# Output projection with residual and LayerNorm: per-tile release of the accumulators, and the last half's normalisation shared among Vector, Scalar and GpSimd

A Trainium2 kernel in raw Bass, reviewed for correctness before it was run.

## The reference

~~~python
import math
import jax, jax.numpy as jnp
from jax import lax
import numpy as np
D_MODEL = 1024
BATCH = 1
SEQ = 1024
DEPTH = 2
RET_HEADS = 4
RET_DK = 128
RET_DV = 256
RET_CHUNK = 128
RET_THETA = 10000.0
DIL_HEADS = 8
DIL_HD = 64
DIL_PAIRS = ((128, 1), (512, 4), (2048, 16))
DIL_BLOCK = 128
ROPE_THETA = 500000.0
ROPE_DIMS = DIL_HD // 4
GDN_HEADS = 8
GDN_DK = 128
GDN_DV = 128
GDN_CHUNK = 64
GDN_CONV = 4
D_FF = 2816
FFN_CONV = 3
DN_ALPHA = (2.0 * DEPTH) ** 0.25
DN_BETA = (8.0 * DEPTH) ** -0.25
EPS = 1e-5
N_EVEN = (DEPTH + 1) // 2
N_ODD = DEPTH // 2
RET_QK_W = RET_HEADS * RET_DK
RET_V_W = RET_HEADS * RET_DV
DIL_W = DIL_HEADS * DIL_HD
EV_IN = 2 * RET_QK_W + 2 * RET_V_W + 3 * DIL_W
EV_MIX = RET_V_W + DIL_W
GDN_W = GDN_HEADS * GDN_DK
OD_IN = 4 * GDN_W + 2 * GDN_HEADS
kernel_name = "hybrid_retention_dilated_gdn_deepnorm"
F32 = jnp.float32
def _layernorm(x, g, b):
    xf = x.astype(F32)
    mu = jnp.mean(xf, -1, keepdims=True)
    var = jnp.mean(jnp.square(xf - mu), -1, keepdims=True)
    return ((xf - mu) * lax.rsqrt(var + EPS) * g.astype(F32) + b.astype(F32)).astype(x.dtype)
def _rms(xf):
    return xf * lax.rsqrt(jnp.mean(xf * xf, -1, keepdims=True) + EPS)
def _l2norm(xf):
    return xf * lax.rsqrt(jnp.sum(xf * xf, -1, keepdims=True) + 1e-6)
def _heads(t, n_heads):
    b, s, w = t.shape
    return t.reshape(b, s, n_heads, w // n_heads).transpose(0, 2, 1, 3)
def _merge(t):
    b, h, s, d = t.shape
    return t.transpose(0, 2, 1, 3).reshape(b, s, h * d)
def _rotary(x, positions, n_rot, theta):
    half = n_rot // 2
    inv = jnp.power(theta, -jnp.arange(half, dtype=F32) * 2.0 / n_rot)
    ang = positions.astype(F32)[:, None, :, None] * inv
    cos, sin = jnp.cos(ang), jnp.sin(ang)
    xf = x.astype(F32)
    x1, x2 = xf[..., :half], xf[..., half:n_rot]
    out = jnp.concatenate([x1 * cos - x2 * sin, x2 * cos + x1 * sin, xf[..., n_rot:]], -1)
    return out.astype(x.dtype)
def _causal_dwconv(x, w):
    k_w = w.shape[0]
    s = x.shape[1]
    xp = jnp.pad(x, ((0, 0), (k_w - 1, 0), (0, 0)))
    return sum(xp[:, j:j + s] * w[j] for j in range(k_w))
def _retention(q, k, v):
    b, h, s, dk = q.shape
    dv = v.shape[-1]
    c = RET_CHUNK
    n = s // c
    lg = jnp.log1p(-jnp.power(2.0, -5.0 - jnp.arange(h, dtype=F32)))
    idx = jnp.arange(c, dtype=F32)
    rel = idx[:, None] - idx[None, :]
    dmat = jnp.where(rel >= 0, jnp.exp(jnp.maximum(rel, 0.0) * lg[:, None, None]), 0.0)
    zeta = jnp.exp((c - 1 - idx) * lg[:, None])
    xi = jnp.exp((idx + 1) * lg[:, None])
    g_chunk = jnp.exp(c * lg)
    qc = q.reshape(b, h, n, c, dk)
    kc = k.reshape(b, h, n, c, dk)
    vc = v.reshape(b, h, n, c, dv)
    scores = jnp.einsum('bhnid,bhnjd->bhnij', qc, kc) * dmat[None, :, None]
    o_intra = jnp.einsum('bhnij,bhnje->bhnie', scores, vc)
    kv = jnp.einsum('bhnjd,bhnje->bhnde', kc * zeta[None, :, None, :, None], vc)
    def step(r_state, kv_n):
        return r_state * g_chunk[None, :, None, None] + kv_n, r_state
    _, r_prev = lax.scan(step, jnp.zeros((b, h, dk, dv), F32), jnp.moveaxis(kv, 2, 0))
    r_prev = jnp.moveaxis(r_prev, 0, 2)
    o_inter = jnp.einsum('bhnid,bhnde->bhnie', qc, r_prev) * xi[None, :, None, :, None]
    return (o_intra + o_inter).reshape(b, h, s, dv)
def _dilated_branch(q, k, v, window, dilation):
    b, h, s, hd = q.shape
    L = s // dilation
    wd = window // dilation
    qb_sz = DIL_BLOCK
    nb = -(-L // qb_sz)
    lp = nb * qb_sz
    def sub(t):
        t = t.reshape(b, h, L, dilation, hd).transpose(0, 1, 3, 2, 4)
        return jnp.pad(t, ((0, 0), (0, 0), (0, 0), (0, lp - L), (0, 0)))
    def band(t):
        tb = t.reshape(b, h, dilation, nb, qb_sz, hd)
        prev = jnp.pad(tb, ((0, 0), (0, 0), (0, 0), (1, 0), (0, 0), (0, 0)))[:, :, :, :nb]
        return jnp.concatenate([prev, tb], axis=4)
    qs = sub(q).reshape(b, h, dilation, nb, qb_sz, hd)
    kb = band(sub(k))
    vb = band(sub(v))
    qpos = jnp.arange(nb)[:, None] * qb_sz + jnp.arange(qb_sz)[None, :]
    kpos = jnp.arange(nb)[:, None] * qb_sz - qb_sz + jnp.arange(2 * qb_sz)[None, :]
    dist = qpos[:, :, None] - kpos[:, None, :]
    mask = (dist >= 0) & (dist <= wd) & (kpos[:, None, :] >= 0)
    sc = jnp.einsum('bhrnqd,bhrnkd->bhrnqk', qs, kb).astype(F32) * (hd ** -0.5)
    sc = jnp.where(mask, sc, -jnp.inf)
    m = jnp.max(sc, -1)
    p = jnp.exp(sc - m[..., None])
    l = jnp.sum(p, -1)
    o = jnp.einsum('bhrnqk,bhrnkd->bhrnqd', p, vb.astype(F32)) / l[..., None]
    def unsub(t):
        tail = t.shape[5:]
        t = t.reshape(b, h, dilation, lp, *tail)[:, :, :, :L]
        t = jnp.moveaxis(t, 2, 3)
        return t.reshape(b, h, s, *tail)
    return unsub(o), unsub(m), unsub(l)
def _dilated_attention(q, k, v):
    outs = [_dilated_branch(q, k, v, w, r) for (w, r) in DIL_PAIRS]
    m_all = jnp.stack([m for (_, m, _) in outs])
    m_max = jnp.max(m_all, 0)
    wts = jnp.stack([l * jnp.exp(m - m_max) for (_, m, l) in outs])
    o_all = jnp.stack([o for (o, _, _) in outs])
    return jnp.sum(wts[..., None] * o_all, 0) / jnp.sum(wts, 0)[..., None]
def _even_mixer(x, positions, w_in, w_out):
    hproj = x @ w_in
    sizes = (RET_QK_W, RET_QK_W, RET_V_W, RET_V_W, DIL_W, DIL_W, DIL_W)
    offs = [0]
    for sz in sizes:
        offs.append(offs[-1] + sz)
    qa, ka, va, ga, qb, kb, vb = [hproj[..., offs[i]:offs[i + 1]] for i in range(len(sizes))]
    qa = _rotary(_heads(qa, RET_HEADS), positions, RET_DK, RET_THETA).astype(F32)
    ka = _rotary(_heads(ka, RET_HEADS), positions, RET_DK, RET_THETA).astype(F32) * (RET_DK ** -0.5)
    ya = _rms(_retention(qa, ka, _heads(va, RET_HEADS).astype(F32)))
    ya = (_merge(ya) * jax.nn.silu(ga.astype(F32))).astype(x.dtype)
    qb = _rotary(_heads(qb, DIL_HEADS), positions, ROPE_DIMS, ROPE_THETA)
    kb = _rotary(_heads(kb, DIL_HEADS), positions, ROPE_DIMS, ROPE_THETA)
    yb = _merge(_dilated_attention(qb, kb, _heads(vb, DIL_HEADS))).astype(x.dtype)
    return jnp.concatenate([ya, yb], -1) @ w_out
def _gated_delta_rule(q, k, v, beta, g):
    b, h, s, dk = q.shape
    dv = v.shape[-1]
    c = GDN_CHUNK
    n = s // c
    ch = lambda t: t.reshape(b, h, n, c, *t.shape[3:])
    q, k, v, beta, g = ch(q), ch(k), ch(v), ch(beta), ch(g)
    gc = jnp.cumsum(g, -1)
    tri = jnp.tril(jnp.ones((c, c), bool))
    strict = jnp.tril(jnp.ones((c, c), bool), -1)
    diff = gc[..., :, None] - gc[..., None, :]
    decay = jnp.where(tri, jnp.exp(jnp.where(tri, diff, 0.0)), 0.0)
    kb = k * beta[..., None]
    a_mat = jnp.eye(c, dtype=F32) + jnp.where(strict, jnp.einsum('bhnid,bhnjd->bhnij', kb, k) * decay, 0.0)
    rhs = jnp.concatenate([v * beta[..., None], kb * jnp.exp(gc)[..., None]], -1)
    sol = lax.linalg.triangular_solve(a_mat, rhs, left_side=True, lower=True, unit_diagonal=True)
    u, w = sol[..., :dv], sol[..., dv:]
    attn = jnp.where(tri, jnp.einsum('bhnid,bhnjd->bhnij', q, k) * decay, 0.0)
    glast = gc[..., -1]
    k_dec = k * jnp.exp(glast[..., None] - gc)[..., None]
    q_dec = q * jnp.exp(gc)[..., None]
    def step(state, inp):
        qd_n, u_n, w_n, attn_n, kd_n, gl_n = inp
        v_new = u_n - jnp.einsum('bhcd,bhde->bhce', w_n, state)
        o_n = jnp.einsum('bhcd,bhde->bhce', qd_n, state) + jnp.einsum('bhij,bhje->bhie', attn_n, v_new)
        state = state * jnp.exp(gl_n)[..., None, None] + jnp.einsum('bhcd,bhce->bhde', kd_n, v_new)
        return state, o_n
    xs = tuple(jnp.moveaxis(t, 2, 0) for t in (q_dec, u, w, attn, k_dec, glast))
    _, o = lax.scan(step, jnp.zeros((b, h, dk, dv), F32), xs)
    return jnp.moveaxis(o, 0, 2).reshape(b, h, s, dv)
def _odd_mixer(x, w_in, conv_w, a_log, dt_bias, norm_w, w_out):
    hproj = x @ w_in
    qkv = jax.nn.silu(_causal_dwconv(hproj[..., :3 * GDN_W], conv_w))
    gate = hproj[..., 3 * GDN_W:4 * GDN_W]
    b_raw = hproj[..., 4 * GDN_W:4 * GDN_W + GDN_HEADS].astype(F32)
    a_raw = hproj[..., 4 * GDN_W + GDN_HEADS:].astype(F32)
    q = _l2norm(_heads(qkv[..., :GDN_W], GDN_HEADS).astype(F32)) * (GDN_DK ** -0.5)
    k = _l2norm(_heads(qkv[..., GDN_W:2 * GDN_W], GDN_HEADS).astype(F32))
    v = _heads(qkv[..., 2 * GDN_W:], GDN_HEADS).astype(F32)
    beta = jax.nn.sigmoid(b_raw).transpose(0, 2, 1)
    g = (-jnp.exp(a_log.astype(F32)) * jax.nn.softplus(a_raw + dt_bias.astype(F32))).transpose(0, 2, 1)
    o = _rms(_gated_delta_rule(q, k, v, beta, g)) * norm_w.astype(F32)
    o = (_merge(o) * jax.nn.silu(gate.astype(F32))).astype(x.dtype)
    return o @ w_out
def _conv_ffn(x, w_up, conv_w, conv_b, w_down):
    hproj = _causal_dwconv(x @ w_up, conv_w) + conv_b
    gate, val = hproj[..., :D_FF], hproj[..., D_FF:]
    return (jax.nn.silu(gate) * val) @ w_down
def setup_inputs(seed: int = 0) -> dict:
    key = jax.random.key(seed)
    ks = jax.random.split(key, 20)
    nrm = lambda kk, shape, scale: jax.random.normal(kk, shape, F32) * scale
    x = nrm(ks[0], (BATCH, SEQ, D_MODEL), 1.0)
    start = jax.random.randint(ks[1], (BATCH, 1), 0, 4096, dtype=jnp.int32)
    positions = start + jnp.arange(SEQ, dtype=jnp.int32)[None, :]
    ev_w_in = nrm(ks[2], (N_EVEN, D_MODEL, EV_IN), D_MODEL ** -0.5)
    ev_w_out = nrm(ks[3], (N_EVEN, EV_MIX, D_MODEL), EV_MIX ** -0.5 * DN_BETA)
    od_w_in = nrm(ks[4], (N_ODD, D_MODEL, OD_IN), D_MODEL ** -0.5)
    od_conv_w = nrm(ks[5], (N_ODD, GDN_CONV, 3 * GDN_W), GDN_CONV ** -0.5)
    od_a_log = jnp.log(jax.random.uniform(ks[6], (N_ODD, GDN_HEADS), F32, 1.0, 16.0))
    dt = jnp.exp(jax.random.uniform(ks[7], (N_ODD, GDN_HEADS), F32, math.log(1e-3), math.log(1e-1)))
    od_dt_bias = dt + jnp.log(-jnp.expm1(-dt))
    od_norm_w = 1.0 + nrm(ks[8], (N_ODD, GDN_DV), 0.02)
    od_w_out = nrm(ks[9], (N_ODD, GDN_W, D_MODEL), GDN_W ** -0.5 * DN_BETA)
    ffn_w_up = nrm(ks[10], (DEPTH, D_MODEL, 2 * D_FF), D_MODEL ** -0.5)
    ffn_conv_w = nrm(ks[11], (DEPTH, FFN_CONV, 2 * D_FF), FFN_CONV ** -0.5)
    ffn_conv_b = nrm(ks[12], (DEPTH, 2 * D_FF), 0.01)
    ffn_w_down = nrm(ks[13], (DEPTH, D_FF, D_MODEL), D_FF ** -0.5 * DN_BETA)
    ln1_g = 1.0 + nrm(ks[14], (DEPTH, D_MODEL), 0.02)
    ln1_b = nrm(ks[15], (DEPTH, D_MODEL), 0.01)
    ln2_g = 1.0 + nrm(ks[16], (DEPTH, D_MODEL), 0.02)
    ln2_b = nrm(ks[17], (DEPTH, D_MODEL), 0.01)
    return {"x": x, "positions": positions, "ev_w_in": ev_w_in, "ev_w_out": ev_w_out,
            "od_w_in": od_w_in, "od_conv_w": od_conv_w, "od_a_log": od_a_log,
            "od_dt_bias": od_dt_bias, "od_norm_w": od_norm_w, "od_w_out": od_w_out,
            "ffn_w_up": ffn_w_up, "ffn_conv_w": ffn_conv_w, "ffn_conv_b": ffn_conv_b,
            "ffn_w_down": ffn_w_down, "ln1_g": ln1_g, "ln1_b": ln1_b,
            "ln2_g": ln2_g, "ln2_b": ln2_b}
def reference(x, positions, ev_w_in, ev_w_out, od_w_in, od_conv_w, od_a_log, od_dt_bias,
              od_norm_w, od_w_out, ffn_w_up, ffn_conv_w, ffn_conv_b, ffn_w_down,
              ln1_g, ln1_b, ln2_g, ln2_b):
    for layer in range(DEPTH):
        j = layer // 2
        if layer % 2 == 0:
            mix = _even_mixer(x, positions, ev_w_in[j], ev_w_out[j])
        else:
            mix = _odd_mixer(x, od_w_in[j], od_conv_w[j], od_a_log[j], od_dt_bias[j],
                             od_norm_w[j], od_w_out[j])
        x = _layernorm(DN_ALPHA * x + mix, ln1_g[layer], ln1_b[layer])
        ffn = _conv_ffn(x, ffn_w_up[layer], ffn_conv_w[layer], ffn_conv_b[layer], ffn_w_down[layer])
        x = _layernorm(DN_ALPHA * x + ffn, ln2_g[layer], ln2_b[layer])
    return x
_drawn_inputs = setup_inputs
def setup_inputs(seed=0):
    import zlib
    import numpy as np
    out = dict(_drawn_inputs(seed))
    spreads = {}
    factors = {'od_norm_w': 24.525, 'ffn_conv_b': 8.0, 'ln1_b': 3.571, 'ln2_b': 3.768}
    for name, (base, spread) in spreads.items():
        noise = np.random.default_rng([zlib.crc32(name.encode()), seed]).standard_normal(out[name].shape)
        drawn = base * np.exp(spread * noise) if base else spread * noise
        out[name] = __import__('jax').numpy.asarray(drawn.astype(out[name].dtype))
    for name, factor in factors.items():
        out[name] = (out[name] * factor).astype(out[name].dtype)
    return out
~~~

## The kernel before

This version passed the check below.

Parts that the change does not touch are left out, as marked.

~~~python
from contextlib import ExitStack
import numpy as np
import concourse.bass as bass
import concourse.mybir as mybir
from concourse.alu_op_type import AluOpType as ALU
P = 128
SEQ = 1024
D = 1024
TT = SEQ // P
KD = D // P
NB = 512
HALF_T = TT // 2
HALF = SEQ // 2
RET_HEADS, RET_DK, RET_DV = 4, 128, 256
DIL_HEADS, DIL_HD = 8, 64
DIL_PAIRS = ((128, 1), (512, 4), (2048, 16))
ROPE_DIMS = DIL_HD // 4
EV_IN = 2 * RET_HEADS * RET_DK + 2 * RET_HEADS * RET_DV + 3 * DIL_HEADS * DIL_HD
EV_MIX = RET_HEADS * RET_DV + DIL_HEADS * DIL_HD
RET_IN = 2 * RET_HEADS * RET_DK + 2 * RET_HEADS * RET_DV
GDN_HEADS, GDN_DK, GDN_DV, GDN_CONV = 8, 128, 128, 4
GDN_W = GDN_HEADS * GDN_DK
D_FF = 2816
KF = D_FF // P
FFN_CONV = 3
DN_ALPHA = (2.0 * 2) ** 0.25
EPS = 1e-5
ACT = mybir.ActivationFunctionType
AX = mybir.AxisListType
# ... lines 30 to 33 left out
class Scope:
# ... lines 35 to 37 left out
    def sbuf(self, name, shape, dt=F32, side=None):
        return self.ctx.enter_context(self.nc.sbuf_tensor(f"{self.prefix}_{name}", shape, dt, side=side))
    def psum(self, name, shape, dt=F32):
        return self.ctx.enter_context(self.nc.psum_tensor(f"{self.prefix}_{name}", shape, dt))
    def sem(self, name):
        self.sems.append(self.nc.alloc_semaphore(name=f"{self.prefix}_{name}"))
# ... lines 44 to 50 left out
class Beside:
    def __init__(self, **steps):
        self.steps = steps
    def run(self, name, eng):
        if name in self.steps:
            self.steps[name](eng)
def project_tokens(nc, name, xhi, xlo, w, n_tiles, out, x_dram=None, beside=None):
    with ExitStack() as ctx:
# ... lines 59 to 61 left out
        w_lo = sc.sbuf("w_lo", [P, KD, NB], F32R)
        stage = sc.sbuf("stage", [P, 2, HALF_T, NB])
        acc = sc.psum("acc", [P, 2, HALF_T, NB])
        w_in = [sc.sem(f"w_in{s}") for s in range(2)]
        hi_ready = sc.sem("hi_ready")
# ... lines 67 to 71 left out
        KH = KD // 2
        if x_dram is not None:
            x_raw = sc.sbuf("x_raw", [P, KD, SEQ])
            x_in = [[sc.sem(f"x_in{h}_{k}") for k in range(KD)] for h in range(2)]
            x_hi_ready = sc.sem("x_hi_ready")
            x_lo_ready = sc.sem("x_lo_ready")
        other = beside(Scope(nc, ctx, f"{name}_beside"), [acc[:, 1, 0], acc[:, 1, 1]]) if beside else None
        def half(h):
            return slice(h * HALF, (h + 1) * HALF)
        block = ctx.enter_context(nc.Block())
        @block.sync
        def _(sp):
# ... lines 84 to 92 left out
            for s in range(2):
                load_w(0, s)
                if x_dram is not None:
                    for k in range(s * KH, (s + 1) * KH):
                        load_x(0, k)
            if x_dram is not None:
                for k in range(KD):
                    load_x(1, k)
# ... lines 101 to 104 left out
        def _(act):
# ... lines 106 to 119 left out
            def store_half(n, h):
                if h == 0:
                    act.wait_ge(half_done, n + 1)
                else:
                    act.wait_ge(w_used, KD * (n + 2))
                act.wait_ge(stored[h], 16 * n + 16)
# ... lines 126 to 129 left out
            if other:
                other.run("act_early", act)
            split_hi(0, x_dram is not None)
            if x_dram is not None:
                for k in range(KD):
                    split_x(1, k)
# ... lines 136 to 146 left out
        def _(dve):
# ... lines 148 to 158 left out
            if other:
                other.run("dve_early", dve)
            split_lo(0, x_dram is not None)
            if x_dram is not None:
                for k in range(KD):
                    split_x(1, k)
# ... lines 165 to 169 left out
        def _(pe):
            def products(n, first):
                for h in range(2):
                    if first and h == 1 and other:
                        other.run("pe_halfway", pe)
                    pe.wait_ge(acc_free, 2 * n + h + 1)
                    for k in range(KD):
                        if h == 0:
                            pe.wait_ge(lo_ready, KD * (n + 1) + k + 1)
                        if first and x_dram is not None:
                            pe.wait_ge(x_lo_ready, h * KD + k + 1)
                        for t in range(HALF_T):
                            tok = slice(h * HALF + t * P, h * HALF + (t + 1) * P)
                            pe.matmul(acc[:, h, t], xhi[:, k, tok], w_hi[:, k], start=(k == 0), stop=False)
# ... lines 184 to 186 left out
                        if h == 1:
                            mm.then_inc(w_used, 1)
                        if h == 0 and k == KD - 1:
                            mm.then_inc(half_done, 1)
                        if first and h == 0 and k == 1 and other:
                            other.run("pe_between", pe)
            pe.sem_inc(w_used, KD)
# ... lines 194 to 198 left out
def ffn_up(nc, name, xhi, xlo, w, taps_dram, h):
    with ExitStack() as ctx:
# ... lines 201 to 227 left out
        def _(pe):
            pe.sem_inc(prod_done, 4)
            with pe.Fori(0, KF // 2) as i:
                for s in range(2):
# ... lines 232 to 234 left out
                    for g in range(2):
                        for k in range(KD):
                            for ww, xx in ((w_hi, xhi), (w_hi, xlo), (w_lo, xhi)):
                                for hf in range(2):
                                    tok = slice(hf * HALF, (hf + 1) * HALF)
                                    mm = pe.matmul(acc[:, s, g, tok], ww[:, s, g, k], xx[:, k, tok],
                                                   start=(k == 0 and ww is w_hi and xx is xhi),
                                                   stop=(k == KD - 1 and ww is w_lo))
                        mm.then_inc(prod_done, 1)
        @block.scalar
        def _(act):
# ... lines 246 to 249 left out
            def last_tap(j, s):
                act.wait_ge(h_done, j + 1)
                for g in range(2):
                    act.wait_ge(prod_done, 2 * j + g + 5)
                    act.activation(conv[:, g], acc[:, s, g], ACT.Identity, bias=tap(j, g, FFN_CONV),
                                   scale=tap(j, g, FFN_CONV - 1)).then_inc(tap_done, 1)
                act.wait_ge(gate_done, 2 * j + 1)
                act.activation(conv[:, 0], conv[:, 0], ACT.Silu).then_inc(gate_done, 1)
# ... lines 258 to 267 left out
        def _(dve):
            dve.sem_inc(lo_ready, 1)
            dve.sem_inc(acc_free, 2)
            dve.sem_inc(h_done, 1)
            def split_lo(j, s):
                dve.wait_ge(hi_ready, j + 1)
                dve.tensor_tensor(w_lo[:, s], w_raw[:], f32(w_hi[:, s]), ALU.subtract).then_inc(lo_ready, 1)
            def other_taps(j, s):
                for g in range(2):
                    dve.wait_ge(tap_done, 2 * j + g + 1)
                    c = conv[:, g]
                    dve.scalar_tensor_tensor(out=c[:, 1:SEQ], in0=acc[:, s, g, 0:SEQ - 1], scalar=tap(j, g, 1),
                                             in1=c[:, 1:SEQ], op0=ALU.mult, op1=ALU.add).then_inc(tap_added, 1)
                    dve.wait_ge(tap_added, 2 * j + g + 1)
                    last = dve.scalar_tensor_tensor(out=c[:, 2:SEQ], in0=acc[:, s, g, 0:SEQ - 2],
                                                    scalar=tap(j, g, 0), in1=c[:, 2:SEQ],
                                                    op0=ALU.mult, op1=ALU.add)
                    last.then_inc(gate_done if g == 0 else acc_free, 1)
                dve.wait_ge(gate_done, 2 * j + 2)
                dve.wait_ge(acc_free, j + 3)
                dve.tensor_tensor(h[:, ds(j, 1), :].rearrange("p a t -> p (a t)"), conv[:, 0], conv[:, 1],
                                  ALU.mult).then_inc(h_done, 1)
            dve.wait_ge(taps_in, 16)
            split_lo(0, 0)
            with dve.Fori(0, KF // 2 - 1) as i:
                for s in range(2):
                    split_lo(2 * i + s + 1, 1 - s)
                    other_taps(2 * i + s, s)
            split_lo(KF - 1, 1)
            other_taps(KF - 2, 0)
            other_taps(KF - 1, 1)
def project_out(nc, name, a, k_tiles, w, resid, gain, bias, ident, out, hi=None, lo=None):
    with ExitStack() as ctx:
        sc = Scope(nc, ctx, name)
        w_raw = sc.sbuf("w_raw", [P, 2, D])
        w_hi = sc.sbuf("w_hi", [P, 2, D], F32R)
        w_lo = sc.sbuf("w_lo", [P, 2, D], F32R)
        a_hi = sc.sbuf("a_hi", [P, 2, HALF], F32R)
        a_lo = sc.sbuf("a_lo", [P, 2, HALF], F32R)
        y = sc.sbuf("y", [P, TT, D])
        gain_b = sc.sbuf("gain_b", [P, D])
        bias_b = sc.sbuf("bias_b", [P, D])
        stats = sc.sbuf("stats", [P, TT, 2, 6])
        mean_var = sc.sbuf("mean_var", [P, TT, 2])
        rstd = sc.sbuf("rstd", [P, TT, 1])
        power = sc.sbuf("power", [P, 1])
        acc = sc.psum("acc", [P, HALF_T, 2, NB])
        w_in = [sc.sem(f"w_in{s}") for s in range(2)]
        resid_in = sc.sem("resid_in")
        affine_in = sc.sem("affine_in")
        power_set = sc.sem("power_set")
        hi_ready = sc.sem("hi_ready")
        lo_ready = sc.sem("lo_ready")
        step_done = sc.sem("step_done")
        summed = sc.sem("summed")
        stats_done = sc.sem("stats_done")
        moments = sc.sem("moments")
        rstd_ready = sc.sem("rstd_ready")
        centred = sc.sem("centred")
        finished = sc.sem("finished")
        turned = sc.sem("turned")
        hi_copied = sc.sem("hi_copied")
        lo_copied = sc.sem("lo_copied")
        stored = sc.sem("stored")
        KP = k_tiles // 2
        PEELED = 8
        def sums(t):
            return acc[:, t % HALF_T].rearrange("p b n -> p (b n)")
        def turned_ps(t):
            return sums(t).rearrange("p (k t) -> p k t", t=P)
        block = ctx.enter_context(nc.Block())
        @block.sync
        def _(sp):
            def load(step, k, s):
                sp.wait_ge(lo_ready, 2 * step + 2)
                sp.dma_start(w_raw[:, s], w[ds(k, 1)].rearrange("a p n -> (a p) n")).then_inc(w_in[s], 16)
            load(0, 0, 0)
            load(1, 1, 1)
            for k in range(2, 6):
                load(k, k, k % 2)
                for t in (2 * k - 4, 2 * k - 3):
                    sp.dma_start(y[:, t], resid[t * P:(t + 1) * P, :]).then_inc(resid_in, 16)
            sp.dma_start(gain_b[:], gain.broadcast_to([P, D])).then_inc(affine_in, 16)
            sp.dma_start(bias_b[:], bias.broadcast_to([P, D])).then_inc(affine_in, 16)
            for hf in range(2):
                with sp.Fori(3 - 3 * hf, KP) as i:
                    for s in range(2):
                        load(hf * k_tiles + 2 * i + s, 2 * i + s, s)
            for t in range(TT):
                sp.wait_ge(finished, t + 1)
                sp.dma_start(out[t * P:(t + 1) * P, :], y[:, t]).then_inc(stored, 16)
            sp.wait_ge(stored, 16 * TT)
        @block.scalar
        def _(act):
            for hf in range(2):
                with act.Fori(0, KP) as i:
                    for s in range(2):
                        step = hf * k_tiles + 2 * i + s
                        act.wait_ge(step_done, step + 1)
                        act.copy(a_hi[:, s], a[:, ds(2 * i + s, 1), hf * HALF:(hf + 1) * HALF]
                                 .rearrange("p a t -> p (a t)")).then_inc(hi_ready, 1)
                        act.wait_ge(w_in[s], 16 * (hf * KP + i) + 16)
                        act.copy(w_hi[:, s], w_raw[:, s]).then_inc(hi_ready, 1)
            if hi is not None:
                for t in range(TT):
                    act.wait_ge(turned, t + 1)
                    act.copy(hi[:, :, t * P:(t + 1) * P], turned_ps(t)).then_inc(hi_copied, 1)
        @block.tensor
        def _(pe):
            pe.sem_inc(step_done, 2)
            def products(step, s, hf, first, last):
                pe.wait_ge(lo_ready, 2 * step + 6)
                for t in range(HALF_T):
                    if first and hf == 1:
                        pe.wait_ge(summed, t + 1)
                    tok = slice(t * P, (t + 1) * P)
                    for aa, ww in ((a_hi, w_hi), (a_hi, w_lo), (a_lo, w_hi)):
                        for n in range(2):
                            mm = pe.matmul(acc[:, t, n], aa[:, s, tok], ww[:, s, n * NB:(n + 1) * NB],
                                           start=(first and aa is a_hi and ww is w_hi),
                                           stop=(last and aa is a_lo))
                mm.then_inc(step_done, 1)
            for hf in range(2):
                base = hf * k_tiles
                products(base, 0, hf, True, False)
                products(base + 1, 1, hf, False, False)
                with pe.Fori(1, KP - 1) as i:
                    for s in range(2):
                        products(base + 2 * i + s, s, hf, False, False)
                products(base + k_tiles - 2, 0, hf, False, False)
                products(base + k_tiles - 1, 1, hf, False, True)
            if hi is not None:
                for t in range(TT):
                    pe.wait_ge(finished, t + 1)
                    if t < HALF_T:
                        pe.wait_ge(summed, HALF_T + t + 1)
                    else:
                        pe.wait_ge(lo_copied, t - HALF_T + 1)
                    for k in range(KD):
                        mm = pe.transpose(turned_ps(t)[:, k], y[:, t, k * P:(k + 1) * P], ident[:])
                    mm.then_inc(turned, 1)
        @block.vector
        def _(dve):
            dve.sem_inc(lo_ready, 4)
            dve.memset(power[:], -0.5).then_inc(power_set, 1)
            def split_lo(hf, k, s):
                step = hf * k_tiles + k
                dve.wait_ge(hi_ready, 2 * step + 1)
                dve.tensor_tensor(a_lo[:, s], a[:, ds(k, 1), hf * HALF:(hf + 1) * HALF].rearrange("p a t -> p (a t)"),
                                  f32(a_hi[:, s]), ALU.subtract).then_inc(lo_ready, 1)
                dve.wait_ge(hi_ready, 2 * step + 2)
                dve.tensor_tensor(w_lo[:, s], w_raw[:, s], f32(w_hi[:, s]), ALU.subtract).then_inc(lo_ready, 1)
            def add_resid(t):
                dve.scalar_tensor_tensor(out=y[:, t], in0=y[:, t], scalar=DN_ALPHA, in1=sums(t),
                                         op0=ALU.mult, op1=ALU.add).then_inc(summed, 1)
            def tile_moments(t):
                dve.wait_ge(summed, t + 1)
                for b in range(2):
                    dve.bn_stats(stats[:, t, b], y[:, t, b * NB:(b + 1) * NB]).then_inc(stats_done, 1)
                dve.wait_ge(stats_done, 2 * t + 2)
                dve.bn_aggr(mean_var[:, t], stats[:, t].rearrange("p b c -> p (b c)")).then_inc(moments, 1)
            def centre(t):
                dve.wait_ge(moments, t + 1)
                dve.scalar_tensor_tensor(out=y[:, t], in0=y[:, t], scalar=mean_var[:, t, 0:1], in1=gain_b[:],
                                         op0=ALU.subtract, op1=ALU.mult).then_inc(centred, 1)
            def finish(t):
                dve.wait_ge(centred, t + 1)
                dve.wait_ge(rstd_ready, 2 * t + 2)
                dve.scalar_tensor_tensor(out=y[:, t], in0=y[:, t], scalar=rstd[:, t], in1=bias_b[:],
                                         op0=ALU.mult, op1=ALU.add).then_inc(finished, 1)
            def turned_lo(t):
                if hi is not None:
                    tok = slice(t * P, (t + 1) * P)
                    dve.wait_ge(hi_copied, t + 1)
                    dve.tensor_tensor(lo[:, :, tok], turned_ps(t), f32(hi[:, :, tok]), ALU.subtract).then_inc(lo_copied, 1)
            with dve.Fori(0, KP) as i:
                for s in range(2):
                    split_lo(0, 2 * i + s, s)
            split_lo(1, 0, 0)
            dve.wait_ge(step_done, 2 + k_tiles)
            dve.wait_ge(resid_in, 16 * TT)
            dve.wait_ge(affine_in, 32)
            for t in range(HALF_T):
                add_resid(t)
            for k in range(1, PEELED):
                split_lo(1, k, k % 2)
                if k <= 2:
                    tile_moments(2 * k - 2)
                    tile_moments(2 * k - 1)
                elif k <= 2 + HALF_T:
                    centre(k - 3)
                    finish(k - 3)
            if KP > PEELED // 2:
                with dve.Fori(PEELED // 2, KP) as i:
                    for s in range(2):
                        split_lo(1, 2 * i + s, s)
            dve.wait_ge(step_done, 2 + 2 * k_tiles)
            add_resid(HALF_T)
            for t in range(HALF_T, TT):
                if t + 1 < TT:
                    add_resid(t + 1)
                tile_moments(t)
            for t in range(HALF_T, TT):
                centre(t)
                turned_lo(t - HALF_T)
                finish(t)
            for t in range(HALF_T, TT):
                turned_lo(t)
        @block.gpsimd
        def _(pool):
            pool.wait_ge(power_set, 1)
            for t in range(TT):
                pool.wait_ge(moments, t + 1)
                pool.tensor_scalar(rstd[:, t], mean_var[:, t, 1:2], EPS, None, ALU.add).then_inc(rstd_ready, 1)
                pool.wait_ge(rstd_ready, 2 * t + 1)
                pool.tensor_tensor(rstd[:, t], rstd[:, t], power[:], ALU.pow).then_inc(rstd_ready, 1)
ROT_A = RET_DK // 2
ROT_B = ROPE_DIMS // 2
ROT = ROT_A + ROT_B
TWO_PI_1 = 6.28125
TWO_PI_2 = float(np.array([np.float32(2 * np.pi - 6.28125)]).view(np.int32).__and__(-4096).view(np.float32)[0])
TWO_PI_3 = float(2 * np.pi - TWO_PI_1 - TWO_PI_2)
ROUND = 1.5 * 2.0 ** 23
def inverse_frequencies():
    def steps(theta, n_rot):
        half = np.arange(n_rot // 2, dtype=np.float32)
        return np.power(np.float32(theta), -half * np.float32(2) / np.float32(n_rot))
    return np.concatenate([steps(10000.0, RET_DK), steps(500000.0, ROPE_DIMS)])[None]
def rotary_tables(sc, positions, inv_freq, cos, sin):
    pos_i = sc.sbuf("pos_i", [P, TT], I32)
    pos = sc.sbuf("pos", [P, TT])
    inv = sc.sbuf("inv", [P, ROT])
    ang = sc.sbuf("ang", [P, TT, ROT])
    turns = sc.sbuf("turns", [P, TT, ROT])
    loaded = sc.sem("loaded")
    step = sc.sem("step")
    reduced = sc.sem("reduced")
    tables_done = sc.sem("tables_done")
    def loads(sp):
        sp.dma_start(pos_i[:], positions).then_inc(loaded, 16)
        sp.dma_start(inv[:], inv_freq.broadcast_to([P, ROT])).then_inc(loaded, 16)
    def reduce_angles(dve):
        count = [0]
        def then_wait(op):
            count[0] += 1
            op.then_inc(step, 1)
            dve.wait_ge(step, count[0])
        dve.wait_ge(loaded, 32)
        then_wait(dve.tensor_copy(pos[:], pos_i[:]))
        then_wait(dve.tensor_tensor(ang[:], pos[:].unsqueeze(2).broadcast_to([P, TT, ROT]),
                                    inv[:].unsqueeze(1).broadcast_to([P, TT, ROT]), ALU.mult))
        for table, quarter in ((sin, 0.0), (cos, 0.25)):
            then_wait(dve.tensor_scalar(turns[:], ang[:], 1.0 / (2 * np.pi), quarter, ALU.mult, ALU.add))
            then_wait(dve.tensor_scalar(turns[:], turns[:], ROUND, None, ALU.add))
            then_wait(dve.tensor_scalar(turns[:], turns[:], -ROUND, None, ALU.add))
            then_wait(dve.scalar_tensor_tensor(out=table[:], in0=turns[:], scalar=-TWO_PI_1, in1=ang[:],
                                               op0=ALU.mult, op1=ALU.add))
            then_wait(dve.scalar_tensor_tensor(out=table[:], in0=turns[:], scalar=-TWO_PI_2, in1=table[:],
                                               op0=ALU.mult, op1=ALU.add))
            then_wait(dve.scalar_tensor_tensor(out=table[:], in0=turns[:], scalar=-TWO_PI_3, in1=table[:],
                                               op0=ALU.mult, op1=ALU.add))
            then_wait(dve.tensor_scalar(table[:], table[:], quarter * 2 * np.pi, None, ALU.add))
# ... lines 530 to 540 left out
def retention_constants():
# ... lines 542 to 544 left out
    rel = idx[None, :] - idx[:, None]
    scale = RET_DK ** -0.5
    mask = np.where(rel[:, None, :] >= 0, np.exp(np.maximum(rel, 0)[:, None, :] * lg[None, :, None]), 0.0) * scale
    xi = np.exp((idx[:, None] + 1) * lg[None, :])
    zeta = np.exp((P - 1 - idx[:, None]) * lg[None, :]) * scale
    return mask.astype(np.float32), np.concatenate([xi, zeta], 1).astype(np.float32), [float(x) for x in np.exp(P * lg)]
def by_pairs(eng, body):
    with eng.Fori(0, TT // 2 - 1) as i:
        for s in range(2):
            body(2 * i + s, s, True)
    body(TT - 2, 0, True)
    body(TT - 1, 1, False)
def by_chunks(eng, body):
    body(0, 0, False, True, True)
    body(1, 1, True, True, True)
    with eng.Fori(1, TT // 2 - 1) as i:
        for s in range(2):
            body(2 * i + s, s, True, True, True)
    body(TT - 2, 0, True, True, False)
    body(TT - 1, 1, True, False, False)
def retention(nc, hp, mask_dram, factor_dram, chunk_decay, ident, cos, sin, a, dil_q, dil_k):
    H, W = RET_HEADS, RET_HEADS * RET_DK
    V0, G0, B0 = 2 * W, 2 * W + H * RET_DV, RET_IN
    NBH = 2 * DIL_HEADS
    with ExitStack() as ctx:
# ... lines 570 to 573 left out
        rot = sc.sbuf("rot", [P, 2, 2 * H, RET_DK])
        scaled = sc.sbuf("scaled", [P, 2 * H, RET_DK])
        prod = sc.sbuf("prod", [P, 4, 2 * H, ROT_A])
        prod_b = sc.sbuf("prod_b", [P, 4, NBH, ROT_B])
# ... lines 578 to 583 left out
        sumsq = sc.sbuf("sumsq", [P, 2, H])
        rstd = sc.sbuf("rstd", [P, 2, H])
        power = sc.sbuf("power", [P, H])
        eps = sc.sbuf("eps", [P, H])
# ... lines 588 to 642 left out
        def _(dve):
# ... lines 644 to 664 left out
            def output(n, s):
# ... lines 666 to 668 left out
                for h in range(H):
                    dve.scalar_tensor_tensor(out=y[:, h], in0=o_ps[:, h], scalar=rstd[:, s, h:h + 1],
                                             in1=gate[:, s, h], op0=ALU.mult, op1=ALU.mult).then_inc(y_done, 1)
            def body(n, s, prev, one, two):
# ... lines 673 to 690 left out
        def _(pool):
# ... lines 692 to 695 left out
            def rotate(n, s):
# ... lines 697 to 713 left out
                pool.wait_ge(kv_done, 1 + n)
                pool.tensor_tensor(scaled[:], rot[:, s], factor[:].unsqueeze(2).broadcast_to([P, 2 * H, RET_DK]),
                                   ALU.mult).then_inc(scaled_done, 1)
            def output_norm(n, s):
                pool.wait_ge(squared, 4 + 4 * n + 4)
                pool.tensor_tensor(rstd[:, s], sumsq[:, s], eps[:], ALU.add).then_inc(rstd_step, 1)
                pool.wait_ge(rstd_step, 2 * n + 1)
                pool.tensor_tensor(rstd[:, s], rstd[:, s], power[:], ALU.pow).then_inc(rstd_step, 1)
            def body(n, s, prev, one, two):
                if prev:
# ... lines 724 to 730 left out
        def _(pe):
# ... lines 732 to 740 left out
            def body(n, s, prev, one, two):
# ... lines 742 to 747 left out
                for h in range(H):
                    mm = pe.transpose(t_ps[:, 2 * H + h], scaled[:, h], ident[:])
                mm.then_inc(turned, 1)
                pe.wait_ge(state_ready, 4 + 4 * n)
                pe.wait_ge(vg_in[s], 8 * (n - s) + 16)
                for h in range(H):
                    v = vg[:, s, h * RET_DV:(h + 1) * RET_DV]
                    mm = pe.matmul(kv_ps[:, h], scaled[:, H + h], v, start=True, stop=True)
                mm.then_inc(kv_done, 1)
                pe.wait_ge(feat_ready, n + 1)
# ... lines 758 to 781 left out
        def _(act):
# ... lines 783 to 788 left out
            def body(n, s, prev, one, two):
# ... lines 790 to 808 left out
                for h in range(H):
                    act.activation(squares[:, h], o_ps[:, h], ACT.Square, scale=RET_DV ** -0.5,
                                   accum_out=sumsq[:, s, h:h + 1]).then_inc(squared, 1)
            by_chunks(act, body)
            output(TT - 1)
UNITS = 3 * TT
DIL_W = DIL_HEADS * DIL_HD
DIL_OUT = DIL_HD + 2
MASKED = -1e30
# ... lines 818 to 830 left out
BRANCHES = (1, 2, 0)
# ... lines 832 to 837 left out
def dilated(nc, hp, masks, ident, parts, q_t, k_t, a):
    V0 = RET_IN + 2 * DIL_W
    H, K0 = DIL_HEADS, RET_HEADS * RET_DV // P
    KC = DIL_W // P
    TILE0 = 2 * TT
    SUM, PEAK = DIL_HD, DIL_HD + 1
    with ExitStack() as ctx:
# ... lines 845 to 885 left out
        weighed = sc.sem("weighed")
        scaled = sc.sem("scaled")
        totals = sc.sem("totals")
        inverted = sc.sem("inverted")
# ... lines 890 to 905 left out
        def queries(u):
            return branch_columns(q_t, *units[u]) if u >= TILE0 else q_u[:, u % 2]
        def keys_of(u):
            return branch_columns(k_t, *units[u]) if u >= TILE0 else k_u[:, u % 3]
        def tile(u):
            return u - TILE0 if u >= TILE0 else None
        def own(tiles, before):
            return tiles if before else tiles.rearrange("p (h b) t -> p h b t", b=2)[:, :, 1]
        def keys(before):
            return slice(0 if before else P, 2 * P)
        @block.sync
        def _(sp):
# ... lines 918 to 950 left out
        def _(pe):
            def score(u):
# ... lines 953 to 956 left out
                for pair in range(H // 2):
                    for b in range(0 if has_before(u) else 1, 2):
                        for parity in range(2):
                            d = slice(parity * DIL_HD, (parity + 1) * DIL_HD)
# ... lines 961 to 965 left out
            def turn_probs(u, high):
                for h in range(H // 2):
                    for b in range(0 if has_before(u) else 1, 2):
                        mm = pe.transpose(pt_ps[:, 2 * h + b], probs[:, u % 2, high * (H // 2) + h, b * P:(b + 1) * P],
                                          ident[:])
                mm.then_inc(pt_high if high else pt_low, 1)
            score(0)
            score(1)
            for u in range(UNITS):
# ... lines 975 to 984 left out
                if u == 0:
                    pe.wait_ge(ones_set, 1)
                else:
                    pe.wait_ge(o_copied, 2 * u)
                for h in range(H):
                    if h == H // 2:
                        pe.wait_ge(high_copied, u + 1)
                    if has_before(u):
                        pe.matmul(o_ps[:, h], probs_t[:, 2 * h], v_window(u - 1, h), start=True, stop=False)
                    mm = pe.matmul(o_ps[:, h], probs_t[:, 2 * h + 1], v_window(u, h), start=not has_before(u), stop=True)
                mm.then_inc(o_done, 1)
            pe.wait_ge(maxed, 8 * UNITS)
# ... lines 997 to 1005 left out
        def _(act):
            def exps(u, high):
                for h in range(H // 2 * high, H // 2 * (high + 1)):
                    if h % 4 == 0:
                        act.wait_ge(negated, 2 * u + h // 4 + 1)
                    p = probs[:, u % 2, h, keys(has_before(u))]
                    act.activation(p, p, ACT.Exp, bias=neg_peak[:, u % 2, h]).then_inc(exp_done, 1)
            def copy_probs(u, high):
                act.wait_ge(pt_high if high else pt_low, u + 1)
                half = slice(H, 2 * H) if high else slice(0, H)
                act.copy(own(probs_t[:, half], has_before(u)), own(pt_ps, has_before(u))
                         ).then_inc(high_copied if high else low_copied, 1)
            def weigh(t):
                act.wait_ge(diff, t + 1)
# ... lines 1020 to 1035 left out
        def _(dve):
# ... lines 1037 to 1054 left out
            def differences(t):
# ... lines 1056 to 1067 left out
                if t > 1:
                    dve.wait_ge(scaled, t - 1)
                dve.tensor_tensor(weight[:, t % 2], peaks, top[:, t % 2].unsqueeze(1).broadcast_to([P, 3, H]), ALU.subtract
                                  ).then_inc(diff, 1)
            def sums(t):
                dve.wait_ge(scaled, t + 1)
                if t > 1:
                    dve.wait_ge(y_done, t - 1)
# ... lines 1076 to 1084 left out
            for u in range(UNITS):
                t = tile(u)
                dst = part[:, u % 2] if t is None else gathered[:, 0, t]
                if t is None and u > 1:
                    dve.wait_ge(stored[u % 2], 16 * (u // 2))
                dve.tensor_copy(dst[:, :, PEAK:PEAK + 1], peak[:, u % 2]).then_inc(peak_copied, 1)
# ... lines 1091 to 1109 left out
        def _(pool):
# ... lines 1111 to 1115 left out
            for t in range(TT):
                pool.wait_ge(weighed, t + 1)
                pool.tensor_tensor(gathered[:, :, t], gathered[:, :, t],
                                   weight[:, t % 2].unsqueeze(3).broadcast_to([P, 3, H, DIL_OUT]), ALU.mult).then_inc(scaled, 1)
                pool.wait_ge(inverted, t + 1)
                pool.tensor_tensor(y[:, t], total[:, t % 2, :, 0:DIL_HD], inverse[:, t % 2].broadcast_to([P, H, DIL_HD]),
                                   ALU.mult).then_inc(y_done, 1)
def conv_tokens(nc, name, xhi, xlo, w, taps_dram, ident, n_tiles, out):
    with ExitStack() as ctx:
# ... lines 1125 to 1146 left out
        def tap(j, c):
            return taps[:, ds(j, 1), c:c + 1].rearrange("p a c -> p (a c)")
        def by_tile_pairs(eng, body):
            with eng.Fori(0, n_tiles // 2 - 1) as i:
                for s in range(2):
# ... lines 1152 to 1188 left out
        def _(act):
# ... lines 1190 to 1196 left out
            def last_tap(j, s):
                act.wait_ge(prod_done, 2 + j + 1)
                act.wait_ge(turned, j + 1)
                act.activation(conv[:, s], acc[:, s], ACT.Copy, scale=tap(j, GDN_CONV - 1)).then_inc(tap_done, 1)
            def finish(j, s):
                act.wait_ge(acc_free, 2 + j + 1)
# ... lines 1203 to 1222 left out
        def _(dve):
# ... lines 1224 to 1228 left out
            def body(j, s, one, two):
                dve.wait_ge(tap_done, j + 1)
                for back in range(1, GDN_CONV):
                    if back > 1:
                        dve.wait_ge(tap_added, 2 * j + back - 1)
                    dve.scalar_tensor_tensor(out=conv[:, s, back:SEQ], in0=acc[:, s, 0:SEQ - back],
                                             scalar=tap(j, GDN_CONV - 1 - back), in1=conv[:, s, back:SEQ],
                                             op0=ALU.mult, op1=ALU.add
                                             ).then_inc(tap_added if back < GDN_CONV - 1 else acc_free, 1)
                if two:
                    split_lo(j + 2, s)
# ... lines 1240 to 1243 left out
def project_decay(sc, lent, xhi, xlo, w_dram, a_log, dt_bias, upper, ident, beta, gates):
    H = GDN_HEADS
# ... lines 1246 to 1289 left out
    def exponentials(act):
# ... lines 1291 to 1293 left out
        act.wait_ge(d_step, 5)
        act.activation(t[0][:], t[0][:], ACT.Exp, scale=-1.0).then_inc(a_step, 1)
        act.wait_ge(d_step, 6)
        act.activation(t[3][:], t[2][:], ACT.Ln).then_inc(a_step, 1)
# ... lines 1298 to 1304 left out
    def gate_steps(dve):
# ... lines 1306 to 1312 left out
        for hf in range(2):
            dve.tensor_copy(rows[:, hf * HALF:(hf + 1) * HALF], lent[hf][0:2 * H]).then_inc(rows_copied, 1)
        dve.wait_ge(projected, 1)
        step(dve.tensor_tensor(t[4][:], acc[:, :, H:2 * H], dt[:].unsqueeze(1).broadcast_to([P, TT, H]), ALU.add))
# ... lines 1317 to 1342 left out
LEVELS = 6
BLK = P // 2
# ... lines 1345 to 1355 left out
def delta_rule(nc, qkv, gate_dram, norm_w, first_dram, joins_dram, upper, ident, beta, gates, a):
    H = GDN_HEADS
    HG = H // 2
    g, gc, exp_gc, exp_rest, exp_all = gates
    with ExitStack() as ctx:
# ... lines 1361 to 1443 left out
        XD = 1 + 2 * LEVELS
# ... lines 1445 to 1597 left out
        def _(act):
# ... lines 1599 to 1601 left out
            act.wait_ge(consts_set, 7)
            def copy(dst, src, ready, count, done, scale=1.0):
                act.wait_ge(ready, count)
                (act.copy(dst, src) if scale == 1.0 else act.mul(dst, src, scale)).then_inc(done, 1)
            def front(m, step, s):
                if step == 0:
# ... lines 1608 to 1638 left out
            def square_outputs(n, fronts):
                act.wait_ge(o_copied, 1 + n + 1)
                act.wait_ge(sq_summed, fronts)
                act.activation(squares[:, 0:H], y[:], ACT.Square, scale=GDN_DV ** -0.5).then_inc(o_squared, 1)
            def body(n, s, prev, one, two):
                for l in range(1, LEVELS + 1):
# ... lines 1645 to 1821 left out
def build(nc, t, out):
    def dram(name, shape):
        return nc.dram_tensor(name, shape, F32).ap()
# ... lines 1825 to 1938 left out
def kernel(**inputs):
# ... lines 1940 to 1943 left out
    for name, a in lay_out(inputs).items():
        feeds[f"in_{name}"] = a
        tensors[name] = nc.dram_tensor(f"in_{name}", a.shape, mybir.dt.from_np(a.dtype), kind="ExternalInput").ap()
    out = nc.dram_tensor("out_y", [SEQ, D], F32, kind="ExternalOutput").ap()
# ... lines 1948 to 1951 left out
~~~

## The change

The change shortens the tail of `project_out`. The tensor engine signals each token tile of a half as its last matmul completes, so Vector adds the residual tile by tile instead of waiting for the whole last step. In the second half, tiles 5 and 7 are normalised away from Vector. GpSimd forms `-mean*rstd`, Scalar applies it with `rstd` in one Identity activation, and GpSimd multiplies by the gain and adds the bias, while Vector finishes tiles 4 and 6 and the low parts of the transposes.

~~~diff
--- before.py
+++ after.py
@@ -310,30 +310,43 @@
         stats = sc.sbuf("stats", [P, TT, 2, 6])
         mean_var = sc.sbuf("mean_var", [P, TT, 2])
         rstd = sc.sbuf("rstd", [P, TT, 1])
         power = sc.sbuf("power", [P, 1])
+        shift = sc.sbuf("shift", [P, HALF_T // 2, 1])
         acc = sc.psum("acc", [P, HALF_T, 2, NB])
         w_in = [sc.sem(f"w_in{s}") for s in range(2)]
         resid_in = sc.sem("resid_in")
         affine_in = sc.sem("affine_in")
         power_set = sc.sem("power_set")
         hi_ready = sc.sem("hi_ready")
         lo_ready = sc.sem("lo_ready")
         step_done = sc.sem("step_done")
+        tile_done = sc.sem("tile_done")
         summed = sc.sem("summed")
         stats_done = sc.sem("stats_done")
         moments = sc.sem("moments")
         rstd_ready = sc.sem("rstd_ready")
         centred = sc.sem("centred")
-        finished = sc.sem("finished")
+        finished = [sc.sem("finished"), sc.sem("finished_beside")]
+        shifted = sc.sem("shifted")
+        nmr_done = sc.sem("nmr_done")
+        normed = sc.sem("normed")
+        scaled = sc.sem("scaled")
         turned = sc.sem("turned")
         hi_copied = sc.sem("hi_copied")
         lo_copied = sc.sem("lo_copied")
         stored = sc.sem("stored")
         KP = k_tiles // 2
         PEELED = 8
         def sums(t):
             return acc[:, t % HALF_T].rearrange("p b n -> p (b n)")
+        def beside(t):
+            return t > HALF_T and t % 2 == 1
+        def wait_finished(eng, t):
+            if beside(t):
+                eng.wait_ge(finished[1], (t - HALF_T) // 2 + 1)
+            else:
+                eng.wait_ge(finished[0], t + 1 if t <= HALF_T else HALF_T + (t - HALF_T) // 2 + 1)
         def turned_ps(t):
             return sums(t).rearrange("p (k t) -> p k t", t=P)
         block = ctx.enter_context(nc.Block())
         @block.sync
@@ -352,10 +365,10 @@
             for hf in range(2):
                 with sp.Fori(3 - 3 * hf, KP) as i:
                     for s in range(2):
                         load(hf * k_tiles + 2 * i + s, 2 * i + s, s)
-            for t in range(TT):
-                sp.wait_ge(finished, t + 1)
+            for t in (0, 1, 2, 3, 4, 6, 5, 7):
+                wait_finished(sp, t)
                 sp.dma_start(out[t * P:(t + 1) * P, :], y[:, t]).then_inc(stored, 16)
             sp.wait_ge(stored, 16 * TT)
         @block.scalar
         def _(act):
@@ -367,10 +380,18 @@
                         act.copy(a_hi[:, s], a[:, ds(2 * i + s, 1), hf * HALF:(hf + 1) * HALF]
                                  .rearrange("p a t -> p (a t)")).then_inc(hi_ready, 1)
                         act.wait_ge(w_in[s], 16 * (hf * KP + i) + 16)
                         act.copy(w_hi[:, s], w_raw[:, s]).then_inc(hi_ready, 1)
-            if hi is not None:
+            def norm_beside(t):
+                act.wait_ge(nmr_done, (t - HALF_T) // 2 + 1)
+                act.activation(y[:, t], y[:, t], ACT.Identity, bias=shift[:, (t - HALF_T) // 2], scale=rstd[:, t]).then_inc(normed, 1)
+            if hi is None:
+                norm_beside(HALF_T + 1)
+                norm_beside(HALF_T + 3)
+            else:
                 for t in range(TT):
+                    if t in (2, 4):
+                        norm_beside(HALF_T + t - 1)
                     act.wait_ge(turned, t + 1)
                     act.copy(hi[:, :, t * P:(t + 1) * P], turned_ps(t)).then_inc(hi_copied, 1)
         @block.tensor
         def _(pe):
@@ -385,8 +406,10 @@
                         for n in range(2):
                             mm = pe.matmul(acc[:, t, n], aa[:, s, tok], ww[:, s, n * NB:(n + 1) * NB],
                                            start=(first and aa is a_hi and ww is w_hi),
                                            stop=(last and aa is a_lo))
+                    if last and t < HALF_T - 1:
+                        mm.then_inc(tile_done, 1)
                 mm.then_inc(step_done, 1)
             for hf in range(2):
                 base = hf * k_tiles
                 products(base, 0, hf, True, False)
@@ -397,9 +420,9 @@
                 products(base + k_tiles - 2, 0, hf, False, False)
                 products(base + k_tiles - 1, 1, hf, False, True)
             if hi is not None:
                 for t in range(TT):
-                    pe.wait_ge(finished, t + 1)
+                    wait_finished(pe, t)
                     if t < HALF_T:
                         pe.wait_ge(summed, HALF_T + t + 1)
                     else:
                         pe.wait_ge(lo_copied, t - HALF_T + 1)
@@ -417,8 +440,13 @@
                                   f32(a_hi[:, s]), ALU.subtract).then_inc(lo_ready, 1)
                 dve.wait_ge(hi_ready, 2 * step + 2)
                 dve.tensor_tensor(w_lo[:, s], w_raw[:, s], f32(w_hi[:, s]), ALU.subtract).then_inc(lo_ready, 1)
             def add_resid(t):
+                hf = t // HALF_T
+                if t % HALF_T < HALF_T - 1:
+                    dve.wait_ge(tile_done, (HALF_T - 1) * hf + t % HALF_T + 1)
+                else:
+                    dve.wait_ge(step_done, 2 + k_tiles * (hf + 1))
                 dve.scalar_tensor_tensor(out=y[:, t], in0=y[:, t], scalar=DN_ALPHA, in1=sums(t),
                                          op0=ALU.mult, op1=ALU.add).then_inc(summed, 1)
             def tile_moments(t):
                 dve.wait_ge(summed, t + 1)
@@ -430,12 +458,12 @@
                 dve.wait_ge(moments, t + 1)
                 dve.scalar_tensor_tensor(out=y[:, t], in0=y[:, t], scalar=mean_var[:, t, 0:1], in1=gain_b[:],
                                          op0=ALU.subtract, op1=ALU.mult).then_inc(centred, 1)
             def finish(t):
-                dve.wait_ge(centred, t + 1)
+                dve.wait_ge(centred, t + 1 if t <= HALF_T else HALF_T + (t - HALF_T) // 2 + 1)
                 dve.wait_ge(rstd_ready, 2 * t + 2)
                 dve.scalar_tensor_tensor(out=y[:, t], in0=y[:, t], scalar=rstd[:, t], in1=bias_b[:],
-                                         op0=ALU.mult, op1=ALU.add).then_inc(finished, 1)
+                                         op0=ALU.mult, op1=ALU.add).then_inc(finished[0], 1)
             def turned_lo(t):
                 if hi is not None:
                     tok = slice(t * P, (t + 1) * P)
                     dve.wait_ge(hi_copied, t + 1)
@@ -443,9 +471,8 @@
             with dve.Fori(0, KP) as i:
                 for s in range(2):
                     split_lo(0, 2 * i + s, s)
             split_lo(1, 0, 0)
-            dve.wait_ge(step_done, 2 + k_tiles)
             dve.wait_ge(resid_in, 16 * TT)
             dve.wait_ge(affine_in, 32)
             for t in range(HALF_T):
                 add_resid(t)
@@ -460,18 +487,18 @@
             if KP > PEELED // 2:
                 with dve.Fori(PEELED // 2, KP) as i:
                     for s in range(2):
                         split_lo(1, 2 * i + s, s)
-            dve.wait_ge(step_done, 2 + 2 * k_tiles)
             add_resid(HALF_T)
             for t in range(HALF_T, TT):
                 if t + 1 < TT:
                     add_resid(t + 1)
                 tile_moments(t)
-            for t in range(HALF_T, TT):
+            for t in range(HALF_T, TT, 2):
                 centre(t)
                 turned_lo(t - HALF_T)
                 finish(t)
+                turned_lo(t - HALF_T + 1)
             for t in range(HALF_T, TT):
                 turned_lo(t)
         @block.gpsimd
         def _(pool):
@@ -480,8 +507,21 @@
                 pool.wait_ge(moments, t + 1)
                 pool.tensor_scalar(rstd[:, t], mean_var[:, t, 1:2], EPS, None, ALU.add).then_inc(rstd_ready, 1)
                 pool.wait_ge(rstd_ready, 2 * t + 1)
                 pool.tensor_tensor(rstd[:, t], rstd[:, t], power[:], ALU.pow).then_inc(rstd_ready, 1)
+                if beside(t):
+                    pool.wait_ge(rstd_ready, 2 * t + 2)
+                    pool.tensor_tensor(shift[:, (t - HALF_T) // 2], mean_var[:, t, 0:1], rstd[:, t], ALU.mult).then_inc(shifted, 1)
+                    pool.wait_ge(shifted, (t - HALF_T) // 2 + 1)
+                    pool.tensor_scalar(shift[:, (t - HALF_T) // 2], shift[:, (t - HALF_T) // 2], -1.0, None, ALU.mult
+                                       ).then_inc(nmr_done, 1)
+            pool.wait_ge(affine_in, 32)
+            for t in (HALF_T + 1, HALF_T + 3):
+                i = (t - HALF_T) // 2
+                pool.wait_ge(normed, i + 1)
+                pool.tensor_tensor(y[:, t], y[:, t], gain_b[:], ALU.mult).then_inc(scaled, 1)
+                pool.wait_ge(scaled, i + 1)
+                pool.tensor_tensor(y[:, t], y[:, t], bias_b[:], ALU.add).then_inc(finished[1], 1)
 ROT_A = RET_DK // 2
 ROT_B = ROPE_DIMS // 2
 ROT = ROT_A + ROT_B
 TWO_PI_1 = 6.28125
~~~

## The check

The check is the build for the chip, then a run in the instruction-level simulator with its race detector on. The run must end, and the outputs must be finite and agree with the reference within bounds. The ways it can end:

A. it passes
B. a data race: two accesses to the same memory (SBUF, PSUM or DRAM) that nothing orders, a PSUM bank conflict among them
C. a semaphore race: a wait that different increments can meet, or an increment or clear that is not ordered with a wait and can change what the wait sees
D. deadlock or hang: instructions wait on each other for ever, whether the build finds the cycle, the simulator stops, or the run times out
E. NaN or inf turns up in an output or on the way
F. wrong values: finite, but they differ from the reference by more than the check allows
G. a read of memory that was never written or still holds another tile's data, or an access out of bounds
H. the build refuses the kernel: no space, an operand or instruction that the hardware rules do not allow, or a check of the builder such as low-precision accumulation
I. the chip stops the program with an error

## The review, before the run

**Accumulator release.** `acc` is `[P, 4, 2, 512]` fp32, which is all eight banks, and each token tile owns two.
- `tile_done` rises on the last matmul of tiles 0, 1 and 2, only when `last`: three per half, six in all.
- `add_resid` waits for 1, 2, 3 in half 0 and 4, 5, 6 in half 1. Tiles 3 and 7 wait for `step_done` at `2 + k_tiles * (hf + 1)`, which is the final step of that half.
- PE reuses tile t in half 1 only after `pe.wait_ge(summed, t + 1)`. Its transposes wait for `summed` at 5 + t. Both still hold.

**Removed whole-step waits.** `split_lo` is ordered by `hi_ready`, and Scalar waits for `step_done` before refilling `a_hi` and `w_hi`. Nothing else leaned on the old waits.

**`finished` counts.** Vector finishes 0–3, 4 and 6, so `finished[0]` reaches 6. `wait_finished` asks 1–5 for tiles 0–4 and 4+1+1 = 6 for tile 6. GpSimd raises `finished[1]` to 1 for tile 5 and 2 for tile 7, matching `(t - 4) // 2 + 1`. The store order 4, 6, 5, 7 uses the same helper and still totals `16 * TT`.

**`centred`.** Increments come from 0–4 and 6; `finish(6)` waits for 6. Correct.

**`shift` and `rstd`.**
- GpSimd waits for `rstd_ready` at 2t+2 before the product.
- It waits for `shifted` before the negation.
- Scalar waits for `nmr_done` 1 and 2.
- `rstd_ready` keeps two increments per tile, so Vector's waits at 10 and 14 remain right.
- Slots are 0 and 1 of a two-slot buffer, each used once.

**`y[:, 5]` and `y[:, 7]`.** The chain runs residual DMA, `add_resid`, `bn_stats`, `bn_aggr`, `moments`, GpSimd, `nmr_done`, Scalar in place, `normed`, GpSimd multiply, `scaled`, GpSimd add, `finished[1]`, then PE and the store. Vector's loop with step 2 never centres these tiles. GpSimd waits for `affine_in` at 32 itself, covering both constant loads.

**Deadlock, with `hi` given (least trusted place).**
- Before `centre(4)`, Vector has done every `add_resid` and `tile_moments`, so GpSimd can supply both shifts.
- Scalar copies transposes 0 and 1, normalises tile 5, copies 2 and 3, then normalises 7. None of this needs `finished` for a tile past 3.
- Vector's `turned_lo(0)` through `turned_lo(3)` need `hi_copied` 1–4, all issued before Scalar waits on `turned` 5.
- PE's tile 4 needs `finished[0]` 5 and `lo_copied` 1; tile 5 needs `finished[1]` 1 and `lo_copied` 2; tile 6 needs 6 and 3; tile 7 needs 2 and 4. Each is reachable.
- `lo_copied` still rises in tile order 0–7.

With `hi` absent, Scalar runs the two activations and `turned_lo` emits nothing.

**Semaphore ownership.** Each new semaphore is raised by one engine in program order, and every final value is waited on inside the block.

**PSUM during transposes.** A rewrite of tile t+4 follows `lo_copied`, which itself follows Scalar's copy through `hi_copied`. Scalar and Vector read different banks when they overlap.

**Operands.** `shift[:, i]` and `rstd[:, t]` are `[P, 1]`. Identity with pointer bias and scale is already used in `ffn_up`. GpSimd touches only SBUF here, as the Trainium skill's PSUM page requires.

**Numerics.** `(y*rstd - mean*rstd)*gain + bias` equals the old form apart from fp32 rounding. The row mean is not large against the deviation, so cancellation is small.

**Space.** Eight more bytes per partition and six more semaphores per call. The outer allocation is not shown, so a small build risk remains.

Chances: A 90%, B 3%, C 2%, D 2%, E 0.5%, F 1%, G 0.5%, H 1%, I 0%.

Forecast: A

## The result

The version passed the check. It also gave the right result on a Trainium2 chip.

## Which parts matter

Each of these was run through the same check:

- the change without its part at lines 470 to 484 (from `for t in range(HALF_T, TT):`) of the kernel before: failed with a data race ("RaceCondition: Single-core race (core 0) / READ(even_out_y) without proper synchronization with prior op WRITE(even_out_y) which is DVE instruction #871, but this READ is only synchronized with DVE instructions through #868. / Prior Instruction I-5269 : DVE TensorScalarPtr wait:S[even_out_moments]>=6 out=[dt.float32@even_out_y_set+5120:[[8192, 128], [1, 1024]]] in=[dt.float32@even_out_y_set+5120:[[8192, 128], [1, 1024]], dt.float32@even_out_mean_var_set+10:[[16, 128], [1, 1]], dt.float32@even_out_gain_b_set:[[1024, 128], [1, 1024]]] op0=AluOpType.subtrac")

## Why

**One owner per tile in the last half.** Vector's loop is now `for t in range(HALF_T, TT, 2):`, which gives t = 4 and 6. Tiles 5 and 7 belong to Scalar and GpSimd. The wait in `finish` follows that split: `dve.wait_ge(centred, t + 1 if t <= HALF_T else HALF_T + (t - HALF_T) // 2 + 1)`. Centred tiles 0–4 make five increments and tile 6 makes the sixth, so `finish(6)` waits for 4 + 1 + 1 = 6.

The run without the part at lines 470 to 484 shows that this loop belongs with that wait. The earlier write it names waits for `even_out_moments` at 6 and writes at `even_out_y_set+5120`. Since 5 × 1024 = 5120 and `centre(t)` waits for t + 1, this write is `centre(5)`.

The message does not name the reader. The code points to `finish(5)`. With the old loop it runs after `centre(5)`, yet its new wait asks for 4 + 0 + 1 = 5, which `centre(4)` already meets. If `turned_lo` emits its instruction and waits are not counted, the order is `centre(4)`, `turned_lo(0)`, `finish(4)`, `centre(5)`. That places `centre(5)` three after `centre(4)`, as #871 is after #868.

By the hunk numbers, that part also spans the GpSimd additions, which stand between old lines 483 and 484. They hold the only increments of `nmr_done` and `finished[1]`. Without them Scalar's activation could not start, so Scalar is not the likely reader. Waits on those semaphores would also never end, but the race was reported first.

**Scalar and GpSimd on `y[:, 5]` and `y[:, 7]`.** `moments` orders GpSimd after Vector's last access. `nmr_done` orders Scalar after the shift, `normed` orders the gain after Scalar, and `scaled` orders the bias after the gain. `finished[1]` then releases PE and the store. GpSimd also waits for `affine_in` at 32 before it reads `gain_b` or `bias_b`. The `affine_in` wait repeats an order that already holds, since Vector waits for `affine_in` at 32 before it raises `moments`. Leaving out any of the other waits would leave two dependent accesses with no semaphore between them (not run).

**Early release of the accumulators.** `if last and t < HALF_T - 1` raises `tile_done` three times per half. `add_resid` waits for 1–3, then 4–6, and for `step_done` on each half's last tile. Each token tile owns two PSUM banks, so Vector and PE work in different banks. PE rewrites a tile in the second half only after `pe.wait_ge(summed, t + 1)`.

**Separate completion counts.** `finished` is now two semaphores, one raised by Vector and one by GpSimd. A single count raised by both could be met by either engine's increment (not run). `wait_finished` asks `finished[0]` for 1–6 and `finished[1]` for 1 and 2, and the highest of each is its exact total.

**No cycle.** With `hi` given, Scalar's order is copies 0 and 1, `norm_beside(5)`, copies 2 and 3, `norm_beside(7)`, then copies 4 to 7. Vector's loop needs `hi_copied` up to 4. Those copies need PE transposes of tiles 0–3, which wait for `finished[0]` at 1–4 and `summed` at 5–8, all raised before Vector's step-2 loop. GpSimd makes both shifts in its first loop, which needs only `power_set`, `moments` and its own semaphores. Every `tile_moments` comes before Vector's step-2 loop. Had Scalar waited for `turned` at 5 before copying tiles 2 and 3, Vector in `turned_lo(2)` would have waited for Scalar. Scalar would have waited for PE's transpose of tile 4, and that transpose takes place only once `finish(4)` and `turned_lo(0)` are done, which come earlier in Vector's order. That order may still complete, and it was not run.

**Not settled.** Only one part was removed in a run. The new `tile_done` waits, the split of `finished` and the placing of `norm_beside` were not tested alone. No timing is shown.

## On a chip

Little is left open here, because this version also gave the right result on a Trainium2 chip. In general a simulator pass does not prove the ordering on silicon. Separately, the Trainium skill's GPSIMD page (for partitions that another Q7 core wrote) and VectorE page report stale reads between consecutive instructions of one engine without a semaphore, and in the new steps the code puts a wait between each dependent pair (`rstd_ready`, `shifted`, `scaled`, `centred`). How often it was run on the chip, and how fast, is not shown.

## The review in hindsight

The forecast of A was right. The deciding steps were the `centred` count ("Increments come from 0–4 and 6; `finish(6)` waits for 6.") and the ownership line ("Vector's loop with step 2 never centres these tiles."). The run with a part left out bears on that pairing: with Vector centring every tile again, a read of `even_out_y` was no longer ordered after `centre(5)`.

The review treated the two as separate checks. It had no need to work out that the new wait is unsafe under the old loop, which is not in the version reviewed: there `finish(5)` would ask for 5, which `centre(4)` already supplies. It named the deadlock walk as the least trusted place, which was reasonable, but the one failure shown by a run, of a version with a part taken out, most likely lay in the count. The walk itself was sound, engine by engine.

## What to carry to other kernels

When some tiles move from one engine to another, recount every semaphore that was indexed by tile number, since the remaining engine now makes fewer increments. Check the wait formula and the loop that feeds it as one unit: here, restoring the old loop under the new formula, with the GpSimd additions left out as well, gave a race on the tile between. On Vector, a same-engine read after write still needs a wait that covers the write or an explicit drain, as the Trainium skill's VectorE page states that the pipeline drain after every op does not make it safe.
